# A change to a kernel

A Trainium2 kernel in Tile. Each change is traced through the code before it is run; then its result is given, and at the end why.

## The inputs

From the reference program:

~~~python
D_MODEL = 1024
BATCH = 1
SEQ = 512
DEPTH = 1
N_META = 16
BLOCK = 128
PAD_FRONT = BLOCK - N_META
N_HEADS = 8
QK_NOPE = 64
QK_ROPE = 32
V_DIM = 64
Q_LORA = 256
KV_LORA = 128
ROPE_THETA = 10000.0
ATTN_SCALE = (QK_NOPE + QK_ROPE) ** -0.5
ATTN_WIDTH = N_HEADS * V_DIM
CONV_DIM = 512
CONV_GROUPS = 8
CONV_W = 3
MIX_WIDTH = ATTN_WIDTH + CONV_DIM
IN_COLS = Q_LORA + KV_LORA + QK_ROPE + 3 * CONV_DIM
SPLITS = [Q_LORA, Q_LORA + KV_LORA, Q_LORA + KV_LORA + QK_ROPE,
          Q_LORA + KV_LORA + QK_ROPE + CONV_DIM, Q_LORA + KV_LORA + QK_ROPE + 2 * CONV_DIM]
N_GROUPS = 4
EXPERTS_PER_GROUP = 8
N_EXPERTS = N_GROUPS * EXPERTS_PER_GROUP
TOP_K = 2
D_FF = 256
EPS = 1e-6
NEG_INF = -1e30
kernel_name = "hymba_mla_shortconv_hier_moe"
_drawn_inputs = setup_inputs
def setup_inputs(seed: int = 0) -> dict:
    key = jax.random.key(seed)
    ks = jax.random.split(key, 32)
    f32 = jnp.float32
    def nrm(k, shape, fan_in):
        return jax.random.normal(k, shape, f32) * (fan_in ** -0.5)
    def gain(k, shape):
        return 1.0 + 0.05 * jax.random.normal(k, shape, f32)
    L = DEPTH
    return {
        "x": jax.random.normal(ks[0], (BATCH, SEQ, D_MODEL), f32),
        "positions": jnp.broadcast_to(jnp.arange(SEQ, dtype=jnp.int32), (BATCH, SEQ)),
        "meta_tokens": jax.random.normal(ks[1], (N_META, D_MODEL), f32),
        "pre_mix_norm": gain(ks[2], (L, D_MODEL)),
        "w_in": nrm(ks[3], (L, D_MODEL, IN_COLS), D_MODEL),
        "q_norm": gain(ks[4], (L, Q_LORA)),
        "w_uq": nrm(ks[5], (L, Q_LORA, N_HEADS * (QK_NOPE + QK_ROPE)), Q_LORA),
        "kv_norm": gain(ks[6], (L, KV_LORA)),
        "w_ukv": nrm(ks[7], (L, KV_LORA, N_HEADS * (QK_NOPE + V_DIM)), KV_LORA),
        "conv_w": nrm(ks[8], (L, CONV_W, CONV_DIM), CONV_W),
        "attn_out_norm": gain(ks[9], (L, ATTN_WIDTH)),
        "conv_out_norm": gain(ks[10], (L, CONV_DIM)),
        "w_out": nrm(ks[11], (L, MIX_WIDTH, D_MODEL), MIX_WIDTH),
        "post_mix_norm": gain(ks[12], (L, D_MODEL)),
        "pre_ffn_norm": gain(ks[13], (L, D_MODEL)),
        "w_group_router": nrm(ks[14], (L, D_MODEL, N_GROUPS), D_MODEL),
        "b_group_router": 0.01 * jax.random.normal(ks[15], (L, N_GROUPS), f32),
        "w_expert_router": nrm(ks[16], (L, D_MODEL, N_EXPERTS), D_MODEL),
        "b_expert_router": 0.01 * jax.random.normal(ks[17], (L, N_EXPERTS), f32),
        "w_gate": nrm(ks[18], (L, N_EXPERTS, D_MODEL, D_FF), D_MODEL),
        "w_up": nrm(ks[19], (L, N_EXPERTS, D_MODEL, D_FF), D_MODEL),
        "w_down": nrm(ks[20], (L, N_EXPERTS, D_FF, D_MODEL), D_FF),
        "w_sh_gate": nrm(ks[21], (L, D_MODEL, D_FF), D_MODEL),
        "w_sh_up": nrm(ks[22], (L, D_MODEL, D_FF), D_MODEL),
        "w_sh_down": nrm(ks[23], (L, D_FF, D_MODEL), D_FF),
        "post_ffn_norm": gain(ks[24], (L, D_MODEL)),
    }
def setup_inputs(seed=0):
    import zlib
    import numpy as np
    out = dict(_drawn_inputs(seed))
    spreads = {}
    factors = {'b_group_router': 82.935, 'b_expert_router': 3.627}
    for name, (base, spread) in spreads.items():
        noise = np.random.default_rng([zlib.crc32(name.encode()), seed]).standard_normal(out[name].shape)
        drawn = base * np.exp(spread * noise) if base else spread * noise
        out[name] = __import__('jax').numpy.asarray(drawn.astype(out[name].dtype))
    for name, factor in factors.items():
        out[name] = (out[name] * factor).astype(out[name].dtype)
    return out
~~~

## The kernel

This version passes the check below. Parts that the changes do not touch are left out, as marked.

~~~python
from contextlib import ExitStack
import concourse.bass as bass
import concourse.tile as tile
from concourse import mybir
from concourse.bass import ds
from concourse._compat import with_exitstack
F32 = mybir.dt.float32
F32R = mybir.dt.float32r
BF = mybir.dt.bfloat16
I32 = mybir.dt.int32
AF = mybir.ActivationFunctionType
OP = mybir.AluOpType
# ... lines 13 to 15 left out
P = 128
D = 1024
NT = 4
H = 8
SEQ = 512
# ... lines 21 to 23 left out
NE = 32
NP = NE // 2
CAP = 64
BIG = 65536
NEG = -1.0e30
NSLOT = 24
SW = 2056
# ... lines 31 to 49 stand in the diff
P_ROUTER = 0
P_ROUTE = 1
G_POOL = 3
LAT = 0.13
LAT_FROM_PE = 0.28
LAT_TO_PE = 0.2
GROUPS = ((0, 3), (3, 4))
POOL_M = 4
class Progress:
    def __init__(self):
        self.t = dict.fromkeys(("PE", "DVE", "ACT", "POOL", "SP", "DMA"), 0.0)
        self.seen = {}
    @staticmethod
    def span(ap):
# ... lines 64 to 66 left out
        shape = list(t.shape)
        row = 1
        for q in shape[1:]:
# ... lines 70 to 72 left out
        p0, lo = divmod(int(ap.offset), row)
        hi = lo + 1 + sum(abs(s) * (n - 1) for s, n in dims[1:])
        return ap.name, lo * size, hi * size, p0, p0 + dims[0][1]
    def when(self, ap, write=False, eng="PE"):
        name, lo, hi, p0, p1 = self.span(ap)
        t = 0.0
        for a, b, q0, q1, end, w, e in self.seen.get(name, ()):
            if (w or write) and a < hi and lo < b and q0 < p1 and p0 < q1:
                if e != eng:
                    end += LAT_FROM_PE if e == "PE" else LAT_TO_PE if eng == "PE" else LAT
                elif e != "PE" and not write:
                    end += LAT
                t = max(t, end)
        return t
    def mark(self, ap, end, write, eng=None):
        name, lo, hi, p0, p1 = self.span(ap)
# ... lines 89 to 94 left out
    def cost(self, eng, op, outs, ins):
        n = max(q.free_size() for q in outs + ins)
        psum = any(q.space == bass.MemoryType.PSUM for q in outs + ins)
        if eng == "ACT":
            return 0.06 + n / 1200
        if eng == "POOL":
# ... lines 101 to 105 left out
    def note(self, eng, op, a, k, cost=None):
# ... lines 107 to 109 left out
        outs = [q for q in (k.pop("accum_out", None), k.pop("out", None)) if q is not None]
        a = list(a)
        if not any(True for q in outs if q is not None) or (a and ap(a[0]) and "out" not in k and len(outs) < 2 and op
                                                           not in ("indirect_dma_start",)):
            if a and ap(a[0]):
                outs.append(a.pop(0))
        ins = [q for q in list(a) + list(k.values()) if ap(q)]
        go = self.t[eng]
        for q in ins:
            go = max(go, self.when(q, eng=eng))
        for q in outs:
            go = max(go, self.when(q, True, eng))
        by = "DMA" if "dma" in op else eng
        if "dma" in op:
            self.t[eng] = go + (1.0 if eng == "POOL" else 0.06)
            size = 128 * 4096 if "indirect" in op else max(q.nbytes() for q in outs)
            go = max(self.t["DMA"], go + 1.2)
            self.t["DMA"] = go + size / 360e3
            end = self.t["DMA"] + 0.9 + (GLAT if "indirect" in op else 0.0)
# ... lines 129 to 136 stand in the diff
            self.mark(q, end, True, by)
class Engine:
    def __init__(self, real, name, progress):
        self.real, self.name, self.progress = real, name, progress
    def __getattr__(self, op):
        f = getattr(self.real, op)
        def call(*a, **k):
# ... lines 144 to 148 left out
def hymba_kernel(ctx: ExitStack, tc: tile.TileContext, xT, xmT, x, meta, cpk, pos, wqkv, wconv, wuq, wukv,
                 wout, we, g_mix, g_ffn, g_post, wr, br, out):
    nc = tc.nc
    cp = ctx.enter_context(tc.tile_pool(name="cp", bufs=1))
    wk = ctx.enter_context(tc.tile_pool(name="wk", bufs=2))
    sl = ctx.enter_context(tc.tile_pool(name="sl", bufs=NSLOT))
    pp = ctx.enter_context(tc.tile_pool(name="pp", bufs=NBANK, space=bass.MemoryType.PSUM))
    dr = ctx.enter_context(tc.tile_pool(name="dr", bufs=1, space=bass.MemoryType.DRAM))
    ctx.enter_context(tc.manual_schedule())
    PR = Progress()
    V, S, G, Y = (Engine(e, n, PR) for e, n in ((nc.vector, "DVE"), (nc.scalar, "ACT"), (nc.gpsimd, "POOL"),
                                                (nc.sync, "SP")))
    T = nc.tensor
    class Slots:
        avail = [0.0] * NSLOT
# ... lines 164 to 177 stand in the diff
            if Slots.queue[0][3] and not Slots.queue[0][3]():
# ... lines 179 to 189 stand in the diff
        pump()
    def got(name):
        if name not in Slots.have:
            raise RuntimeError(f"{name} is not loaded: free {len(Slots.avail)}, keep {Slots.keep}")
        return Slots.have.pop(name)
    banks = []
    held = []
    def done(t):
        if t in held:
            return INF
        r = PR.seen.get(t.name, ())
# ... lines 201 to 203 left out
    def bank(name):
        t = pp.tile([P, 512], F32, name=name, tag="ps")
        if len(banks) >= NBANK:
            old = min(banks, key=done)
            assert done(old) < INF, (name, [b.name for b in banks])
            PR.mark(t, done(old), True)
            banks.remove(old)
        banks.append(t)
        return t
    def small(shape, name, dt=F32, bufs=1):
        return wk.tile(shape, dt, name=name, bufs=bufs)
    work = []
    def spawn(gen, prio):
        work.append([prio, len(work), None, gen])
        work.sort(key=lambda w: w[0])
    def run(until=None):
        while work and not (until and until()):
            now = PR.t["PE"]
# ... lines 222 to 237 left out
    def at(*aps):
        return lambda: max(PR.when(a) for a in aps)
    def free_bank(n=1):
        def f():
            if len(banks) + n <= NBANK:
                return 0.0
            return sorted(done(b) for b in banks)[len(banks) + n - NBANK - 1]
        return f
    def room(n):
        return lambda: 0.0 if len(Slots.avail) >= n else INF
    def loaded(*names):
        return lambda: 0.0 if all(n in Slots.have for n in names) else INF
    def flag(d, *names):
        return lambda: 0.0 if all(n in d for n in names) else INF
    def idle(*eng, early=0.5):
        return lambda: max(PR.t[e] for e in eng) - early
    def every(*needs):
        return lambda: max(f() for f in needs)
    def pe(f, cost, o, *ins, **kw):
        f(o, *ins, **kw)
        PR.note("PE", "mm", (o,) + ins, {}, cost)
# ... lines 259 to 262 left out
    def mm3(o, l, r, start=True, stop=True):
        for n, (a, b) in enumerate(HLPAIRS):
# ... lines 265 to 267 left out
    def tr(o, i, idn=None):
        pe(T.transpose, 0.107, o, i, ident if idn is None else idn)
    def copy(o, i):
        n = o.free_size()
        if max(PR.t["ACT"], PR.t["PE"]) + 0.06 + n / 1200 <= max(PR.t["DVE"], PR.t["PE"]) + 0.065 + n / 960:
            S.activation(o, i, AF.Copy)
        else:
            V.tensor_copy(o, i)
# ... lines 276 to 281 stand in the diff
    posi = cp.tile([P, NT], I32, name="posi")
    mt = slot("mt")
    xmr, xmg = (mt[:, D + i * P:D + (i + 1) * P].rearrange("p (k m) -> p k m", k=8) for i in range(2))
    m1 = slot("m1")
    vm, SMs = m1[:, 0:512], m1[:, 512:1024].rearrange("p (c h m) -> p c h m", c=NT, h=8)
    kmT = m1[:, 1024:1280].rearrange("p (h m) -> p h m", h=8)
    junk = m1.bitcast(BF)[:, 2 * 1280:2 * 1280 + D]
    xr = [slot(f"xr{i}") for i in range(2)]
    wq = [slot(f"wq{i}") for i in range(2)]
    for a, b in ((0, 1), (1, 2), (2, 4), (4, 6), (6, 8)):
        i, o = a // 4, a // 4 * 4
        Y.dma_start(wq[i][:, (a - o) * 416:(b - o) * 416], wqkv[:, a * 416:b * 416])
        if a == 0:
            S.dma_start(ck, cpk)
        Y.dma_start(xr[i][:, (a - o) * XW:(b - o) * XW], xT[:, a * XW:b * XW])
        if a == 2:
            Y.dma_start(xmr, xmT.rearrange("p (k m) -> p k m", k=8))
# ... lines 299 to 301 left out
    for q in range(2):
        Y.dma_start(xs[0][:, q * D:(q + 1) * D], x[q * P:(q + 1) * P, :])
    def queue_load(name, src, n=2048, ok=None):
        Slots.queue.append((name, src, n, ok))
    queue_load("conv0", wconv[0], ok=lambda: True)
    pump()
    Y.dma_start(mt[:NMETA, :D], meta)
    Y.dma_start(posi, pos)
    for q in range(2):
        Y.dma_start(xs[1][:, q * D:(q + 1) * D], x[(2 + q) * P:(3 + q) * P, :])
    queue_load("ukv", wukv, 1024, ok=lambda: True)
    queue_load("uq", wuq, ok=lambda: True)
    pump()
    for i in range(1, 6):
        queue_load(f"conv{i}", wconv[i], ok=lambda i=i: cv["m"] >= 2 * i - 4 and "go" in cv)
    for i in (2, 3, 0, 1):
        queue_load(f"out{i}", wout[:, i * 2048:(i + 1) * 2048],
                   ok=lambda i=i: cv["m"] >= OUT_M and (i >= 2 or "mg" in A))
    pairs = [(j, j + NP) for j in range(NP)]
    for g in [(NE,)] + pairs:
# ... lines 322 to 327 stand in the diff
                            :, a // 512, :, a % 512:a % 512 + b - a], 2 * (b - a))
                continue
            for e in g:
                queue_load((e, i), we[e, i])
    jp = small([P, P], "jp", I32)
    G.iota(jp, pattern=[[1, P]], base=0, channel_multiplier=-1)
    onesb = cp.tile([P, P], BF, name="onesb")
    V.memset(onesb, 1.0)
    ident = cp.tile([P, P], F32, name="ident")
    V.tensor_scalar(ident, jp, 0.0, None, op0=OP.is_equal)
    identb = cp.tile([P, P], BF, name="identb")
    V.tensor_copy(identb, ident)
    maskb = cp.tile([P, P], BF, name="maskb")
    V.tensor_scalar(maskb, jp, 0.0, NEG, op0=OP.is_gt, op1=OP.mult)
    upb = cp.tile([P, P], BF, name="upb")
    V.tensor_scalar(upb, jp, 0.0, None, op0=OP.is_gt)
    ones = cp.tile([P, 1], F32, name="ones")
    G.memset(ones, 1.0)
    neghalf = cp.tile([P, 16], F32, name="neghalf")
    G.memset(neghalf, -0.5)
    iot = cp.tile([P, SEQ], F32, name="iot")
    G.iota(iot, pattern=[[1, SEQ]], base=0, channel_multiplier=0, allow_small_or_imprecise_dtypes=True)
    iop = iot[:, 0:P]
    invf = cp.tile([P, 16], F32, name="invf")
    for i in range(16):
        G.memset(invf[:, i:i + 1], float(1.0 / (10000.0 ** (2 * i / 32.0))))
    G.memset(m1[:, 1024:1280], 0.0)
    sgn = cp.tile([P, NE], F32, name="sgn")
    G.memset(sgn[:, :NP], -1.0)
    G.memset(sgn[:, NP:], 1.0)
    desc = cp.tile([P, NE], F32, name="desc")
    G.iota(desc, pattern=[[-1, NE]], base=NE, channel_multiplier=0, allow_small_or_imprecise_dtypes=True)
    val = cp.tile([P, 2, NT, 2], F32, name="val")
# ... lines 361 to 367 left out
    def split_half(raw, q, name, g=None, lo=None):
        t = slot(name, F32R)
        src, hi = raw[:, q * 1024:(q + 1) * 1024], t.bitcast(F32)[:, :1024]
        if g is None:
            S.activation(t[:, :1024], src, AF.Copy)
            lo = lo or (V if PR.t["DVE"] + 1.2 < PR.t["POOL"] + 2.4 else G)
            lo.tensor_tensor(t[:, 1024:2048], src, hi, op=OP.subtract)
        else:
            S.activation(t[:, :1024], src, AF.Copy, scale=g)
            V.scalar_tensor_tensor(t[:, 1024:2048], src, g, hi, op0=OP.mult, op1=OP.subtract)
        return t
# ... lines 379 to 464 left out
        ps = bank("pss")
# ... lines 466 to 589 left out
        ps = bank("pvm")
# ... lines 591 to 674 left out
        ps = bank("psm")
# ... lines 676 to 688 left out
        V.tensor_reduce(nmm, SMs, axis=AX.X, op=OP.max, negate=True)
# ... lines 690 to 700 left out
        ps = bank("pS")
# ... lines 702 to 720 left out
        ps = bank("pT")
# ... lines 722 to 775 left out
        V.tensor_tensor(ac, OUTP[c], ac, op=OP.mult)
# ... lines 777 to 783 left out
        ps = bank("pas")
# ... lines 785 to 790 left out
    mixs = []
# ... lines 792 to 810 left out
    def mix(c):
        return mixs[c // 2][:, (c % 2) * D:(c % 2 + 1) * D]
# ... lines 813 to 837 left out
    late = {}
    def tT(k, a, b):
        return tTs[k // 4][:, (k % 4) * 512 + a:(k % 4) * 512 + b]
    def tt(c):
        return late[f"x{c // 2}"][:, (c % 2) * D:(c % 2 + 1) * D]
    def attn_out_gen(c, mg):
        yield every(flag(wo, *range(4)), flag(cv, ("co", c)), flag(late, f"x{c // 2}"))
        if c:
            yield flag(cv, ("done", c - 1))
        yield at(*mg, *(wo[k] for k in range(4)))
        ss = small([P, 4], "ss", bufs=4)
        m = mix(c)
        for half in range(2):
            yield free_bank()
            ps = bank("pao")
            for k in range(4):
                mm3(ps, [mg[a][:, k * P:(k + 1) * P] for a in range(2)],
                    [wo[k][:, b * 1024 + half * 512:b * 1024 + (half + 1) * 512] for b in range(2)], k == 0, k == 3)
                yield
            yield flag(cv, ("fin", c))
            o = slice(half * 512, (half + 1) * 512)
            V.scalar_tensor_tensor(m[:, o], ps, sst[:, c, 0:1], m[:, o], op0=OP.mult, op1=OP.add)
            S.activation(junk[:, :512], m[:, o], AF.Square, accum_out=ss[:, half:half + 1])
            (V if c + half >= G_POOL else G).tensor_tensor(m[:, o], m[:, o], late["gb"][:, o], op=OP.mult)
        cv["done", c] = True
        if c == NT - 1:
            keep(3)
            rel(*(wo[k] for k in range(4)), *A["mg"])
            rt["rs"], rt["xg"], sh["hs"] = slot("rs"), slot("xg"), slot("hs")
            keep(0)
        spawn(chain_gen(c, ss), 0 if c == NT - 1 else 1)
    def chain_gen(c, ss):
        gb, m = late["gb"], mix(c)
        yield at(ss)
        V.tensor_tensor(ss[:, 2:3], ss[:, 0:1], ss[:, 1:2], op=OP.add)
        rstd(sst[:, c, 1:2], ss[:, 2:3], 1.0 / D)
# ... lines 874 to 879 stand in the diff
        V.scalar_tensor_tensor(tt(c), m, sst[:, c, 2:3], gb[:, D:2 * D], op0=OP.mult, op1=OP.mult)
        Y.dma_start(t_d[c * P:(c + 1) * P, :], tt(c))
        spawn(router_gen(c), 0 if c == NT - 1 else P_ROUTER)
    def router_gen(c):
        for q in range(2):
            yield every(at(tt(c)), free_bank())
# ... lines 886 to 890 left out
        cv["tT", c] = True
        if "lg" not in rt:
            yield free_bank()
            rt["lg"] = bank("plg")
            held.append(rt["lg"])
        ps = rt["lg"][:, c * 36:(c + 1) * 36]
        yield at(*(tT(k, c * P, (c + 1) * P) for k in (0, 4)))
        mm(ps, ones[0:1].to_broadcast([1, P]), brt, start=True, stop=False)
        for k in range(8):
            mm(ps, tT(k, c * P, (c + 1) * P), wrt[:, k * 36:(k + 1) * 36], start=False, stop=k == 7)
# ... lines 901 to 907 stand in the diff
    sh = {}
    def acc(c):
        return sh["out"][c // 2][:, (c % 2) * D:(c % 2 + 1) * D]
    def shared_gen():
        yield every(loaded((NE, 0), (NE, 1)), flag(sh, "hs"))
        w = [got((NE, i)) for i in range(2)]
        hs_ = sh["hs"]
        for c in range(NT):
            yield flag(cv, ("tT", c))
            yield every(at(*w, *(tT(k, c * P, (c + 1) * P) for k in (0, 4))), free_bank(2))
            ps = bank("psh")
            for g in range(4):
                for k in range(8):
                    o = (k % 4) * 512 + (g % 2) * 256 + (g // 2) * P
                    mm(ps[:, g * P:(g + 1) * P], w[k // 4][:, o:o + P], tT(k, c * P, (c + 1) * P),
                       start=(k == 0), stop=(k == 7))
                    yield
            S.activation(hs_[:, c * 512:(c + 1) * 512], ps, AF.Copy)
        yield flag(cv, ("lg", NT - 1))
        rel(*w, *tTs)
        yield every(flag(rt, "exp"), loaded((NE, 2)))
        wd = got((NE, 2))
        hs = hs_[:, :2048].rearrange("p (c f g n) -> p c f g n", c=NT, f=2, g=2)
# ... lines 931 to 937 stand in the diff
                ps = bank("psd")
# ... lines 939 to 946 stand in the diff
    rowp = cp.tile([P, 2, NT], F32, name="rowp")
    rowb = cp.tile([P, 2, NT], F32, name="rowb")
    cnt = cp.tile([P, NE], F32, name="cnt")
    idx = cp.tile([P, NP], I32, name="idx")
# ... lines 951 to 957 stand in the diff
        def tmp(*shape):
            n = 1
            for q in shape:
                n *= q
            v = rs[:, pos_[0]:pos_[0] + n]
            pos_[0] += n
            return v if len(shape) == 1 else v.rearrange(
                "p (a b) -> p a b" if len(shape) == 2 else "p (a b c) -> p a b c",
                **dict(zip("abc", shape[:-1])))
        d4 = desc[:, NE - 4:NE]
        ohp = [tmp(P) for q in range(8)]
        ohj, mvn, mvw = (tmp(2, NT, NP) for _ in range(3))
        m4, gw, dd = tmp(NT), tmp(NT), tmp(NT)
        pps = ptb = None
        for a, b in GROUPS:
            yield flag(cv, ("lg", b - 1))
# ... lines 974 to 978 left out
            def eq(o, src, m, op=OP.is_equal, by=None):
                k = src.shape[2]
                if n == 1 and by is None:
                    V.tensor_scalar(o[:, 0], src[:, 0], m, None, op0=op)
                elif n == 1:
                    V.scalar_tensor_tensor(o[:, 0], src[:, 0], m, by, op0=op, op1=OP.mult)
                else:
                    V.tensor_tensor(o, src, m[:, :, None].to_broadcast([P, n, k]), op=op)
                    if by is not None:
                        V.tensor_tensor(o, o, by[:, None, :].to_broadcast([P, n, k]), op=OP.mult)
            def best(e, x, src, m, by):
                V.tensor_reduce(m, src, axis=AX.X, op=OP.max)
# ... lines 991 to 995 left out
            me, es, mx1, mx2 = tmp(n, NE), tmp(n, NE), tmp(n), tmp(n)
# ... lines 997 to 1045 left out
            if b == NT:
# ... lines 1047 to 1050 left out
                V.tensor_scalar(tok, ptb[:, :NP], float(BIG), None, op0=OP.add)
            V.tensor_reduce(gw[:, c], ge, axis=AX.X, op=OP.add)
            V.scalar_tensor_tensor(gw[:, c], dd[:, c], 1.0, gw[:, c], op0=OP.add, op1=OP.mult)
            V.reciprocal(val[:, 0, c, 1], gw[:, c])
            V.tensor_mul(val[:, 1, c, 1], val[:, 0, c, 1], dd[:, c])
            V.tensor_tensor(mvw[:, :, c], ohj[:, :, c], val[:, :, c, 1:2].to_broadcast([P, 2, n, NP]), op=OP.mult)
            pos_[0] = at0
        yield at(mvw)
        for k in range(2):
            for q in range(NT):
                mm(ptb[:, NP:2 * NP], ohp[k * NT + q], mvw[:, k, q], start=k + q == 0, stop=k + q == NT)
        V.tensor_copy(wgt, ptb[:, NP:2 * NP])
# ... lines 1063 to 1067 left out
        spawn(pairs_gen(), 5)
        yield idle("DVE")
        overflow_tables()
        rel(rs)
    xg, ov = [], {}
    def gather(j):
        G.indirect_dma_start(out=xg[j % 2], out_offset=None, in_=t_d, in_offset=IOA(ap=idx[:, j:j + 1], axis=0),
                             bounds_check=SEQ - 1, oob_is_err=False)
    def xpose(src, dst):
        for q in range(2):
            ps = bank("pxt")
            for k in range(4):
                tr(ps[:, k * P:(k + 1) * P], src[:, (4 * q + k) * P:(4 * q + k + 1) * P])
            S.activation(dst[:, q * 512:(q + 1) * 512], ps, AF.Copy)
# ... lines 1082 to 1094 stand in the diff
        V.tensor_tensor(y[:, D + o.start:D + o.stop], ps, y.bitcast(F32)[:, o], op=OP.subtract)
    def combine(y, sel, o, c):
        ps = bank("pcb")[:, :o.stop - o.start]
# ... lines 1098 to 1107 stand in the diff
    def overflow_tables():
        rs = rt["rs"]
        nt = rs[:, 0:NE]
        t1 = rs[:, NE:2 * NE]
        inc = [rs[:, (2 + q) * NE:(3 + q) * NE] for q in range(2)]
        V.tensor_scalar(nt, cnt, float(CAP), None, op0=OP.is_gt)
        for q in range(1, 4):
            V.tensor_scalar(t1, cnt, float(CAP + 128 * q), None, op0=OP.is_gt)
            V.tensor_add(nt, nt, t1)
        src = nt
        for n, s in enumerate((1, 2, 4, 8, 16)):
            dst = inc[n % 2]
            V.tensor_copy(dst[:, :s], src[:, :s])
            V.tensor_add(dst[:, s:], src[:, s:], src[:, :NE - s])
            src = dst
        base = inc[1]
        V.tensor_sub(base, src, nt)
        novf = cp.tile([P, 1], I32, name="novf")
        V.tensor_copy(novf, src[:, NE - 1:NE])
# ... lines 1127 to 1132 left out
        V.tensor_tensor(b3, itb, src[:, None, :].to_broadcast([P, 16, NE]), op=OP.is_lt)
        V.tensor_tensor(a3, a3, b3, op=OP.mult)
        V.tensor_tensor(a3, a3, iop[:, None, 0:NE].to_broadcast([P, 16, NE]), op=OP.mult)
        ef = rs[:, 1280:1296]
        V.tensor_reduce(ef, a3, axis=AX.X, op=OP.add)
        eid = cp.tile([P, 16], I32, name="eid")
        V.tensor_copy(eid, ef)
        code = cp.tile([P, 8], F32, name="code")
# ... lines 1141 to 1143 left out
        V.tensor_reduce(code, o3, axis=AX.X, op=OP.add)
# ... lines 1145 to 1147 left out
        V.scalar_tensor_tensor(code, code, 128.0, pk8, op0=OP.mult, op1=OP.add)
        V.tensor_scalar(code, code, float(1 - CAP), None, op0=OP.add)
        g8 = rs[:, 1552:1560]
        V.tensor_scalar(g8, pk8, float(CAP), None, op0=OP.is_ge)
# ... lines 1152 to 1154 left out
    def overflow_loop():
        keep(NSLOT)
        n = nc.values_load(ov["novf"][0:1, 0:1], min_val=0, max_val=16)
        with tc.For_i(0, n, 1) as i:
# ... lines 1159 to 1163 left out
            xgo, xto = lx[:, 0:D], lx[:, D:2 * D]
# ... lines 1165 to 1173 left out
            V.tensor_scalar(io, ps[:, 0:1], float(BIG), None, op0=OP.add)
            V.tensor_scalar(em[:, 0:1], ps[:, 0:1], float(BIG), None, op0=OP.add)
            V.tensor_copy(em[:, 1:2], ps[:, 1:2])
            V.tensor_scalar(ov["code"], ov["code"], -128.0, None, op0=OP.add)
            G.indirect_dma_start(out=xgo, out_offset=None, in_=t_d, in_offset=IOA(ap=io, axis=0),
                                 bounds_check=SEQ - 1, oob_is_err=False)
# ... lines 1180 to 1186 left out
            hidden_t(lzf[:, 256:512], lzf[:, 512:768])
            pd = [bank("pod") for _ in range(2)]
            for half in range(2):
                for f in range(2):
                    mm(pd[half], lzf[:, 512 + f * P:512 + (f + 1) * P],
                       w[2][:, half * 1024 + f * 512:half * 1024 + (f + 1) * 512], start=f == 0, stop=f == 1)
            for half in range(2):
                y_out(pd[half], rt["ys"], HALF[half])
            for half in range(2):
# ... lines 1196 to 1202 stand in the diff
        sg, hd, ht = (wk_[:, D + q * 256:D + (q + 1) * 256] for q in range(3))
# ... lines 1204 to 1213 stand in the diff
                        yield every(at(ys), free_bank())
                        combine(ys, sel, HALF[half], c)
            for i in range(2):
                yield every(loaded(*((e, i) for e in es)), free_bank())
                w = [got((e, i)) for e in es]
# ... lines 1219 to 1225 stand in the diff
                if j == OVF_AT and i == 0:
# ... lines 1227 to 1248 stand in the diff
                xpose(xg[(j + 1) % 2], xt_)
            if j + 3 < NP:
                gather(j + 3)
# ... lines 1252 to 1292 stand in the diff
            col2(ps, ht[:, f * P:(f + 1) * P], [w[q][:, f * 512:(f + 1) * 512] for q in range(2)], f == 0, f == 1)
        y_out(ps, rt["ys"], HALF[half])
    def last_gen(es):
        ys, ht = rt["ys"], rt["wk"][:, D + 512:D + 768]
# ... lines 1297 to 1304 stand in the diff
        def square(a, i, c):
            k = i * NT + c
            S.activation(jk[:, :a.free_size()], a, AF.Square, accum_out=ss[:, k:k + 1])
            v = var[i % 2][:, c:c + 1]
            if i:
                V.scalar_tensor_tensor(v, ss[:, k:k + 1], 1.0 / D, var[1 - i % 2][:, c:c + 1], op0=OP.mult, op1=OP.add)
            else:
                V.tensor_scalar(v, ss[:, k:k + 1], 1.0 / D, EPS, op0=OP.mult, op1=OP.add)
            return v
        def post(i, c, o):
            a = acc(c)[:, o]
            yield at(a)
            G.tensor_tensor(tmc(c, o), a, gp[:, o], op=OP.mult)
            square(a, i, c)
        for i, (a, b) in enumerate(PIECES):
            o, n = slice(a, b), b - a
            yield every(loaded(*((e, 2, a) for e in es)), free_bank(2))
            w = [got((e, 2, a)) for e in es]
            last = i == len(PIECES) - 1
            if last:
                yield every(free_bank(NT + 1), at(*(acc(c)[:, o] for c in range(NT))))
                pa = [bank("pca") for c in range(NT)]
                held.extend(pa)
                for c in range(NT):
                    mm(pa[c][:, :n], ident, acc(c)[:, o], start=True, stop=False)
            yield at(*w, ht)
            ps = bank("pdl")
            for f in range(2):
                col2(ps[:, :n], ht[:, f * P:(f + 1) * P], [w[q][:, f * n:(f + 1) * n] for q in range(2)],
                     f == 0, f == 1)
            y_out(ps[:, :n], ys, o)
            rel(*w)
            for c in range(NT):
                yield every(at(ys[:, o], ys[:, D + a:D + b]), free_bank())
                if last:
                    for q in range(2):
                        mm(pa[c][:, :n], sel[:, c * P:(c + 1) * P], ys[:, q * D + a:q * D + b], start=False, stop=q == 1)
                else:
                    combine(ys, sel, o, c)
                    spawn(post(i, c, o), 6)
        for c in range(NT):
            v = square(pa[c][:, :n], i, c)
# ... lines 1347 to 1353 stand in the diff
    spawn(low_gen(), 1)
    spawn(attn_gen(), 2)
    spawn(conv_split_gen(), 2)
    spawn(out_split_gen(), 3)
# ... lines 1358 to 1364 stand in the diff
    import numpy as np
    def cols(w):
        k, n = w.shape
        return np.ascontiguousarray(w.reshape(k // 128, 128, n).transpose(1, 0, 2).reshape(128, -1))
    def feat(g):
        return g.reshape(-1, 128).T
# ... lines 1371 to 1385 left out
    tiles = [cols(w[:, f * 128:(f + 1) * 128]) for f in range(4) for w in (gc, xi, gb)]
    o["wconv"] = np.ascontiguousarray(np.stack([np.concatenate(tiles[2 * n:2 * n + 2], axis=1) for n in range(6)]))
# ... lines 1388 to 1395 left out
    for src, e in ((("w_gate", "w_up", "w_down"), slice(0, 32)), (("w_sh_gate", "w_sh_up", "w_sh_down"), slice(32, 33))):
        g, u, d = (a[n][0] if e.start == 0 else a[n] for n in src)
# ... lines 1398 to 1411 left out
def kernel(**inputs):
# ... lines 1413 to 1420 left out
    for name in _ORDER:
        arrays[f"in_{name}_dram"] = lay[name]
        args.append(nc.dram_tensor(f"in_{name}_dram", lay[name].shape, _mybir.dt.from_np(lay[name].dtype),
                                   kind="ExternalInput").ap())
    args.append(nc.dram_tensor("out_0_dram", (SEQ, D), _mybir.dt.float32, kind="ExternalOutput").ap())
# ... lines 1426 to 1429 left out
~~~

## The check

Each version is built for the chip and then run in the instruction-level simulator with its race detector on. The run must end, and the outputs must be finite and agree with the reference within bounds. A version can fail by a data race, a semaphore race, a deadlock, NaN or inf, wrong values, a read of memory that it has not written, or a refusal by the build. The simulator fills memory that was never written with NaN and refuses most reads of bytes that still belong to an earlier tile. Tile gives a tile its slot at its first write; tiles of one tag take their slots in the order in which the code first writes them, while other ready work may be reordered; a deadlock over slots is found when the kernel is built.

## Change 1, to the kernel above

~~~diff
--- before.py
+++ after.py
@@ -31,19 +31,13 @@
 OVF_AT = 5
 HLPAIRS = ((0, 0), (0, 1), (1, 0))
 INF = float("inf")
-LOG = 0
 NBANK = 8
-TRACE = None
 WARM = 20
 AHEAD = 2
 OUT_M = 8
 K_WO = 1
 CONV_FIRST = 10
 GLAT = 9.0
-DSPLIT = ()
-RES = 0
-D_LATE = 0.5
-P_SHARED = 8
 W_IDLE = 3.0
 LOOK = 3
 PIECES = ((0, 512), (512, 768), (768, 1024))
@@ -129,8 +123,6 @@
         else:
             end = go + (self.cost(eng, op, outs, ins) if cost is None else cost)
             self.t[eng] = end
-        if TRACE is not None:
-            TRACE.append((eng, op, outs[-1].name, go, end))
         for q in ins:
             self.mark(q, end, False, by)
         for q in outs:
@@ -164,14 +156,10 @@
         keep = NSLOT
         queue = []
         have = {}
-    def log(what):
-        if LOG:
-            print(f"{PR.t['PE']:7.1f} {len(Slots.avail):3d} {Slots.keep:3d} {what} {len(Slots.have)}")
     def slot(name, dt=F32):
         assert Slots.avail, (name, list(Slots.have))
         t = sl.tile([P, SW], dt, name=name, tag="w")
         PR.mark(t, Slots.avail.pop(0), True)
-        log("+ " + name)
         return t
     def pump():
         while Slots.queue and len(Slots.avail) > (Slots.keep if Slots.queue[0][3] is None else 1):
@@ -179,11 +167,10 @@
                 break
             name, src, n, _ = Slots.queue.pop(0)
             t = slot(f"ld {name}")
-            Y.dma_start(t[:, :n] if len(src.shape) == 2 else t[:, :n].rearrange("p (f d) -> p f d", f=2), src)
+            Y.dma_start(t[:, :n] if len(src.shape) == 2 else t[:, :n].rearrange("p (q d) -> p q d", q=2), src)
             Slots.have[name] = t
     def rel(*tiles):
         Slots.avail += [PR.last(t) for t in tiles]
-        log(f"- {len(tiles)}")
         pump()
     def keep(n):
         Slots.keep = n
@@ -276,6 +263,7 @@
     cv = {"m": 0}
     rt = {}
     t_d = dr.tile([SEQ, D], F32, name="t_d")
+    h_d = dr.tile([SEQ, D], F32, name="h_d")
     XW = 514
     ck = cp.tile([P, cpk.shape[1]], F32, name="ck")
     G_PRE, G_Q, G_KV, G_AO, G_CO, C_W = 0, 8, 10, 11, 15, 19
@@ -322,6 +310,8 @@
         for i in range(3):
             if g == pairs[-1] and i == 2:
                 queue_load("gp", g_post[None, :].to_broadcast([P, D]), D)
+                for q in range(2):
+                    queue_load(f"hb{q}", h_d[q * 256:(q + 1) * 256, :].rearrange("(q p) d -> p q d", p=P))
                 for a, b in PIECES:
                     for e in g:
                         queue_load((e, 2, a), we[e, 2].rearrange("p (h f n) -> p h f n", h=2, f=2)[
@@ -874,6 +864,7 @@
         yield at(sst[:, c, 1:2], m)
         V.scalar_tensor_tensor(m, m, sst[:, c, 1:2], tt(c), op0=OP.mult, op1=OP.add)
         S.activation(junk, m, AF.Square, accum_out=ss[:, 3:4])
+        Y.dma_start(h_d[c * P:(c + 1) * P, :], m)
         yield at(ss[:, 3:4])
         rstd(sst[:, c, 2:3], ss[:, 3:4], 1.0 / D)
         yield at(sst[:, c, 2:3])
@@ -901,7 +892,7 @@
         cv["lg", c] = True
         if c == NT - 1:
             keep(4)
-            rel(*late.values(), m1)
+            rel(*late.values(), *mixs, m1)
             rt["wk"], rt["ys"] = slot("wk"), slot("ys", F32R)
             sh["out"] = [slot(f"sho{i}") for i in range(2)]
             keep(0)
@@ -931,7 +922,7 @@
         for f in range(2):
             S.activation(hs[:, :, f, 0], hs[:, :, f, 0], AF.Silu)
             V.tensor_tensor(hs[:, :, f, 1], hs[:, :, f, 1], hs[:, :, f, 0], op=OP.mult)
-        yield every(at(hs_, wd), flag(sh, "acc"))
+        yield at(hs_, wd)
         for c in range(NT):
             for half in range(2):
                 yield free_bank(2)
@@ -939,8 +930,7 @@
                 for f in range(2):
                     mm(ps, hs[:, c, f, 1], wd[:, half * 1024 + f * 512:half * 1024 + (f + 1) * 512],
                        start=f == 0, stop=f == 1)
-                o = acc(c)[:, half * 512:(half + 1) * 512]
-                V.tensor_tensor(o, ps, o, op=OP.add)
+                copy(acc(c)[:, half * 512:(half + 1) * 512], ps)
         rel(hs_, wd)
         sh["done"] = True
     oh = cp.tile([P, 2, NT, NE], BF, name="oh")
@@ -951,7 +941,6 @@
     tok = cp.tile([P, NP], F32, name="tok")
     wgt = cp.tile([P, NP], F32, name="wgt")
     sel = cp.tile([P, SEQ], F32R, name="sel")
-    hts = cp.tile([P, 512], F32R, name="hts")
     def route():
         yield flag(rt, "rs", "lg")
         rs, pos_ = rt["rs"], [0]
@@ -1082,13 +1071,11 @@
     def hidden(ps, w, sg, hd):
         S.activation(sg, ps[:, :256], AF.Silu)
         V.scalar_tensor_tensor(hd, sg, w, ps[:, 256:], op0=OP.mult, op1=OP.mult)
-    def hidden_t(hd, ht, lo=None):
+    def hidden_t(hd, ht):
         ps = bank("pht")
         for f in range(2):
             tr(ps[:, f * P:(f + 1) * P], hd[:, f * P:(f + 1) * P])
         S.activation(ht, ps[:, :256], AF.Copy)
-        if lo is not None:
-            V.tensor_tensor(lo, ps[:, :256], ht.bitcast(F32), op=OP.subtract)
     HALF = [slice(half * 512, (half + 1) * 512) for half in range(2)]
     def y_out(ps, y, o):
         S.activation(y[:, o], ps, AF.Copy)
@@ -1098,10 +1085,7 @@
         for a in range(2):
             mm(ps, sel[:, c * P:(c + 1) * P], y[:, a * D + o.start:a * D + o.stop], start=a == 0, stop=a == 1)
         t = acc(c)[:, o]
-        if "acc" in sh:
-            V.tensor_tensor(t, ps, t, op=OP.add)
-        else:
-            copy(t, ps)
+        V.tensor_tensor(t, ps, t, op=OP.add)
     def col2(ps, l, r, start, stop):
         for q in range(2):
             cols(ps[q * 64:(q + 1) * 64], l[:, q * 64:(q + 1) * 64], r[q], 2, start=start, stop=stop)
@@ -1196,7 +1180,7 @@
                 for c in range(NT):
                     combine(rt["ys"], sel, HALF[half], c)
             rel(*w, lx, lzf)
-        keep(RES)
+        keep(0)
     def pairs_gen():
         ys, wk_ = rt["ys"], rt["wk"]
         xt_ = wk_[:, :D]
@@ -1204,10 +1188,8 @@
         yield every(at(xg[0]), free_bank(2))
         xpose(xg[0], xt_)
         gather(2)
-        keep(RES)
         for j, es in enumerate(pairs):
             ps = None
-            cv["j"] = j
             if j == NP - 1:
                 for half in range(2):
                     for c in range(NT):
@@ -1219,7 +1201,6 @@
                 yield at(*w, xt_)
                 if ps is None:
                     ps = bank("pgu")
-                    dsplit(j)
                 for k in range(4):
                     col2(ps, xt_[:, (4 * i + k) * P:(4 * i + k + 1) * P],
                          [w[q][:, k * 512:(k + 1) * 512] for q in range(2)], i + k == 0, i + k == 4)
@@ -1227,22 +1208,18 @@
                     keep(5)
                 rel(*w)
             hidden(ps, wgt[:, j:j + 1], sg, hd)
-            if j == NP - 2:
+            if j == 1:
                 yield flag(sh, "done")
             if j and j not in (OVF_AT + 1, NP - 1):
                 for c in range(NT):
                     yield every(at(ys), free_bank())
                     combine(ys, sel, HALF[0], c)
             yield every(at(hd), free_bank())
-            if (j, 0, 0) in dws:
-                hidden_t(hd, hts[:, :256], hts[:, 256:])
-            else:
-                hidden_t(hd, ht)
+            hidden_t(hd, ht)
             if j and j not in (OVF_AT + 1, NP - 1):
                 for c in range(NT):
                     yield free_bank()
                     combine(ys, sel, HALF[1], c)
-                sh["acc"] = True
             V.tensor_scalar(sel, iot, tok[:, j:j + 1], None, op0=OP.is_equal)
             if j + 1 < NP:
                 yield every(at(xg[(j + 1) % 2]), free_bank(2))
@@ -1252,41 +1229,18 @@
             if j == NP - 1:
                 spawn(last_gen(es), 5)
                 return
-            if (j, 0, 0) in dws:
-                for half in range(2):
-                    yield every(flag(dws, (j, 0, half), (j, 1, half)), free_bank(2))
-                    w = [dws.pop((j, q, half)) for q in range(2)]
-                    yield at(*w, hts)
-                    ps = bank("pdn")
-                    for f in range(2):
-                        for n, (a, b) in enumerate(HLPAIRS):
-                            col2(ps, hts[:, a * 256 + f * P:a * 256 + (f + 1) * P],
-                                 [t[:, b * D + f * 512:b * D + (f + 1) * 512] for t in w], f + n == 0, f == 1 and n == 2)
-                    y_out(ps, ys, HALF[half])
-                    rel(*w)
-            else:
-                yield every(loaded(*((e, 2) for e in es)), free_bank(2))
-                w = [got((e, 2)) for e in es]
-                yield at(*w, ht)
-                for half in range(2):
-                    down(half, ht, [t[:, half * D:(half + 1) * D] for t in w])
-                rel(*w)
+            yield every(loaded(*((e, 2) for e in es)), free_bank(2))
+            w = [got((e, 2)) for e in es]
+            yield at(*w, ht)
+            for half in range(2):
+                down(half, ht, [t[:, half * D:(half + 1) * D] for t in w])
+            rel(*w)
             if j == OVF_AT:
                 for half in range(2):
                     for c in range(NT):
                         yield every(at(ys), free_bank())
                         combine(ys, sel, HALF[half], c)
                 overflow_loop()
-    dws = {}
-    def dsplit(j):
-        n = [(e, 2) for e in pairs[j]]
-        if (j not in DSPLIT or len(Slots.avail) < 3 or any(q not in Slots.have for q in n) or
-                max(PR.when(Slots.have[q]) for q in n) > PR.t["PE"] + D_LATE):
-            return
-        for q in range(2):
-            for half in range(2):
-                dws[j, q, half] = split_half(Slots.have[n[q]], half, "dw")
-            rel(got(n[q]))
     def down(half, ht, w):
         ps = bank("pdn")
         for f in range(2):
@@ -1297,8 +1251,8 @@
         ss, rf = small([P, len(PIECES) * NT], "ssf"), small([P, NT], "rf")
         var = [small([P, NT], "var", bufs=2) for _ in range(2)]
         jk = small([P, 512], "jk", BF)
-        yield every(loaded("gp"), room(2))
-        gp = got("gp")
+        yield every(loaded("gp", "hb0", "hb1"), room(2))
+        gp, hb = got("gp"), [got("hb0"), got("hb1")]
         tm = [slot(f"tm{q}") for q in range(2)]
         def tmc(c, o=slice(0, D)):
             return tm[c // 2][:, c % 2 * D:(c % 2 + 1) * D][:, o]
@@ -1347,7 +1301,7 @@
             V.tensor_tensor(tmc(c, o), pa[c][:, :n], gp[:, o], op=OP.mult)
             G.tensor_tensor(rf[:, c:c + 1], v, neghalf[:, 0:1], op=OP.pow)
         for c in range(NT):
-            h = mix(c)
+            h = hb[c // 2][:, c % 2 * D:(c % 2 + 1) * D]
             V.scalar_tensor_tensor(h, tmc(c), rf[:, c:c + 1], h, op0=OP.mult, op1=OP.add)
             Y.dma_start(out[c * P:(c + 1) * P, :], h)
     spawn(r_gen(), 0)
@@ -1358,7 +1312,7 @@
     spawn(conv_gen(), 6)
     spawn(conv_out_gen(), 3)
     spawn(route(), P_ROUTE)
-    spawn(shared_gen(), P_SHARED)
+    spawn(shared_gen(), 8)
     run()
     return None
 def _layout(i):
~~~

### Trace

1. The diff in order.
   - Constants `LOG`, `TRACE`, `DSPLIT`, `RES`, `D_LATE`, `P_SHARED` go, with the trace append and the `log` calls.
   - `pump` renames the letters of its rearrange.
   - `h_d`, a DRAM tile [512, 1024] fp32, is new.
   - `hb0` and `hb1` join the load queue after `gp`.
   - `chain_gen` stores `m` to `h_d`.
   - `router_gen` at c = 3 also releases `*mixs` (2 slots of tag "w").
   - `shared_gen` drops `flag(sh, "acc")` and copies into `acc` instead of adding.
   - `hts`, `dws`, `dsplit`, the `lo` output and the high/low down branch go.
   - `combine` always adds.
   - `keep(RES)` goes at the start of the pairs and becomes `keep(0)` after the overflow loop.
   - The `flag(sh, "done")` wait moves from j = 14 to j = 1.
   - `last_gen` waits for and takes `hb0` and `hb1`, and the final residual comes from them.

2. Removed names. `DSPLIT = ()` made `dsplit` return at once, so `dws` stayed empty and every `(j, 0, 0) in dws` was false. The surviving branch is the one that always ran. `RES` was 0 and `P_SHARED` was 8, so both literals match. No printed line reads `LOG`, `TRACE`, `cv["j"]`, `dws` or `hts` after the change. Left-out lines could, but nothing printed suggests it.

3. Does the removed `keep(RES)` leave a non-zero reserve? `router_gen` ends its c = 3 block with `keep(0)`, and `attn_out_gen` ends its own, earlier block the same way. `pairs_gen` is spawned by `route`, whose last group waits for `("lg", 3)`. That flag is set just before the router's block, with no yield in between. Any `keep` in the left-out lines of `route` cannot be judged. On the printed lines the reserve is already 0.

4. Who initialises `acc`? Formerly the j = 1 combine copied and `shared_gen` added later. Now `shared_gen` does `copy(acc(c)[...], ps)` for 4 values of c and 2 halves, which covers all 4 × 1024 columns of `sh["out"]`, and then sets `sh["done"]`. Could a combine read `acc` before that?
   - j = 0: `if j and ...` is false, so no combine runs; `down` writes `ys`.
   - j = 1: `yield flag(sh, "done")` stands before `combine(ys, sel, HALF[0], c)`.
   - j = 5: the HALF combines and `overflow_loop` come after j = 1. j = 6 skips its combine, as before.
   - j = 15 combines at its top, and `last_gen` follows.
   Every `V.tensor_tensor(t, ps, t)` is therefore traced after the copies. Nothing reads NaN here and nothing is overwritten.

5. Does the j = 1 wait close a circle of generators? `shared_gen` needs `(NE, 0)`, `(NE, 1)`, `hs`, the `tT` flags, `("lg", 3)`, `rt["exp"]`, `(NE, 2)` and two banks. The old need of `sh["acc"]`, which j = 1 produced, would have been a circle, and it is gone. The queue is built from `[(NE,)] + pairs`, so `(NE, 2)` leaves it before any pair weight. If j = 1 has its weights, `(NE, 2)` is loaded or being loaded. The setter of `rt["exp"]` is left out. The old code needed it for a `done` that j = 14 awaited. Could it be set only between j = 1 and j = 14? The printed body of `pairs_gen` sets no such key, and the name points to routing work. The two banks: `pgu` has been read by `hidden` when the wait begins, so it has a finite `done`. Only `held` banks are infinite, and `last_gen` has not yet extended that list. The wait can be met.

6. The copy's operands: PSUM fp32 in, SBUF fp32 out, on ScalarE or VectorE, both of which may read PSUM. The later add takes one PSUM input and one SBUF input, and the Trainium skill (PSUM) allows VectorE at most one tensor input from PSUM. The sum is the same apart from its order.

7. Is the value stored to `h_d` the final residual? `V.scalar_tensor_tensor(m, m, sst, tt(c), ...)` gives m = m·r + x. The Square pass only reads `m`, and the next vector op that takes `m` writes `tt(c)`, not `m`. The old `last_gen` read this same `mix(c)`. The store is traced after the write of `m`, and the next write of those bytes is by a later tile in the slot, which must wait for the release that depends on every accessor, the DMA included.

8. Are all `mixs` accesses traced before the release in `router_gen(3)`? The `chain_gen(c)` instances read `m`. Chain 3 is finished, since it spawned the router. Could chain 2 still be pending? `attn_out_gen` is serial through `("done", c - 1)`, but the chains are separate, and chain 3 has priority 0 against 1 for the others. The old block already released `late.values()`, and `tt(2)` is written in chain 2 by the instruction that makes its last read of `m`. The router also writes `tT` from `tt(2)`. So the mix tiles are finished strictly earlier than tiles already released there. The modelled clock moves a little through the extra store, but only SP and DMA times change in a chain that waits on vector, scalar and GpSimd results. Chain 2 was spawned before the whole of attention output 3, some 48 matmuls, so this order has wide room.

9. Slot count at that block: `late` holds x0, x1 and gb, which with `m1` makes 4, and with `mixs` 6. `keep(4)` lets `pump` take queue entries only while more than 4 are free. Then wk, ys, sho0 and sho1 take 4, and `keep(0)` releases the rest. The assert in `slot` holds.

10. The reload. `h_d[q * 256:(q + 1) * 256, :].rearrange("(q p) d -> p q d", p=P)` has shape [128, 2, 1024]. The destination `t[:, :2048]` viewed with q = 2 has the same shape, and 2048 ≤ 2056. Element (p, a, d) is row q·256 + a·128 + p. `last_gen` reads `hb[c // 2][:, c % 2 * D:...]`, which for c = 3 is hb1, second half, rows 384 to 511. The store for c = 3 wrote rows 384 to 511. The piece loads, also 3-D, work with the renamed letters.

11. Could the reload be issued before the stores? The slice is formed early, but `Y.dma_start` is traced only in `pump`. Ahead of `hb0` stand 3 shared loads, 15 × 6 pair loads, 4 more and `gp`. With 24 slots these drain only as pairs release tiles, long after chain 3. The Trainium skill (DMA) states that two DMAs on one queue are not ordered and that the reader needs the writer's completion semaphore. `h_d` comes from `dr.tile`, so Tile tracks that read after write and inserts the wait, as it does for the gathers from `t_d`. The model's `span` affects estimated time, not synchronisation.

12. Slots at the tail. Held: wk, ys, two sho and one xg, 5 in all. Then gp, hb0 and hb1 make 8, six piece tiles 14, two tm tiles 16, out of 24. The old version held the two mix tiles throughout, so the peak does not rise. `room(2)` is met once the queue is empty. SP order: each load's slot is freed by instructions traced earlier, so no load waits on something behind it.

13. The tail writes `h` in place on `hb` and then stores it. The vector op follows the load through tile tracking, and `out` rows are distinct. Removing `hts` only shrinks SBUF. `h_d` is 2 MiB of DRAM.

14. Weighing. No certain fault appears. The riskiest new access is the residual's round trip through `h_d` with the early release of `mixs`; it is closed by the store standing before the last read of `m` in the chain, and by tracked dependencies on a DRAM tile. Next comes the wait at j = 1, closed by the removal of `flag(sh, "acc")` and the queue order. What remains is left-out code using a removed name or setting a reserve. The version is expected to pass.

Verdict before the run: it passes the check (chance of passing: 86 in 100).

### Result

The version passed the check.

## Why change 1 passed

A near version deadlocked:

~~~text
DeadlockException: Deadlock detected!
Tile pov_3236 (needed by I-3197, BassTileLoopBlock from kernel.py::1158) is waiting for a slot of tag 'ps' of pool 'pp' (bufs=8); only 1 of that tag's slots is held (by psh_2576), but this control-flow block can't start until as many are free as its body uses.
If the tiles on a line above must be live at the same time, raise bufs= for their tag or give some of them another tag.
  line 1426, in kernel: with _tile.TileContext(nc) as tc:
~~~

From that version to this one (the hunks that bear on the fault; 18 others are left out):

~~~diff
--- before.py
+++ after.py
@@ -41,8 +39,4 @@
 CONV_FIRST = 10
 GLAT = 9.0
-DSPLIT = tuple(range(15))
-RES = 3
-D_LATE = 0.5
-P_SHARED = 8
 W_IDLE = 3.0
 LOOK = 3
@@ -932,5 +923,5 @@
             S.activation(hs[:, :, f, 0], hs[:, :, f, 0], AF.Silu)
             V.tensor_tensor(hs[:, :, f, 1], hs[:, :, f, 1], hs[:, :, f, 0], op=OP.mult)
-        yield every(at(hs_, wd), flag(sh, "acc"))
+        yield at(hs_, wd)
         for c in range(NT):
             for half in range(2):
@@ -940,6 +931,5 @@
                     mm(ps, hs[:, c, f, 1], wd[:, half * 1024 + f * 512:half * 1024 + (f + 1) * 512],
                        start=f == 0, stop=f == 1)
-                o = acc(c)[:, half * 512:(half + 1) * 512]
-                V.tensor_tensor(o, ps, o, op=OP.add)
+                copy(acc(c)[:, half * 512:(half + 1) * 512], ps)
         rel(hs_, wd)
         sh["done"] = True
@@ -1099,8 +1086,5 @@
             mm(ps, sel[:, c * P:(c + 1) * P], y[:, a * D + o.start:a * D + o.stop], start=a == 0, stop=a == 1)
         t = acc(c)[:, o]
-        if "acc" in sh:
-            V.tensor_tensor(t, ps, t, op=OP.add)
-        else:
-            copy(t, ps)
+        V.tensor_tensor(t, ps, t, op=OP.add)
     def col2(ps, l, r, start, stop):
         for q in range(2):
@@ -1228,5 +1209,5 @@
                 rel(*w)
             hidden(ps, wgt[:, j:j + 1], sg, hd)
-            if j == NP - 2:
+            if j == 1:
                 yield flag(sh, "done")
             if j and j not in (OVF_AT + 1, NP - 1):
@@ -1235,13 +1216,9 @@
                     combine(ys, sel, HALF[0], c)
             yield every(at(hd), free_bank())
-            if (j, 0, 0) in dws:
-                hidden_t(hd, hts[:, :256], hts[:, 256:])
-            else:
-                hidden_t(hd, ht)
+            hidden_t(hd, ht)
             if j and j not in (OVF_AT + 1, NP - 1):
                 for c in range(NT):
                     yield free_bank()
                     combine(ys, sel, HALF[1], c)
-                sh["acc"] = True
             V.tensor_scalar(sel, iot, tok[:, j:j + 1], None, op0=OP.is_equal)
             if j + 1 < NP:
~~~

The place that could most easily break is `overflow_loop()` at j = `OVF_AT` = 5. By the near version's message, a control-flow block cannot start until as many slots of the tag are free as its body uses. The loop draws its banks from the 8 of tag 'ps'.

`shared_gen` takes `bank("psh")` and yields inside its k loop, before `S.activation(hs_[...], ps, AF.Copy)` empties the bank. If the loop is traced at such a yield, the bank's remaining matmuls and its reader come behind the loop, so it is never freed.

The near version named exactly that: `pov_3236` waits, and the holder is `psh_2576`. There `yield flag(sh, "done")` stood only at `j == NP - 2`, 14, after the loop at 5. Nothing printed made `shared_gen` finish first. `DSPLIT = tuple(range(15))` and `RES = 3` likely moved the modelled schedule.

Now `if j == 1: yield flag(sh, "done")` ends `shared_gen`, with every `psh` and `psd` bank read, before j = 5. That wait is possible because `flag(sh, "acc")` is gone and `shared_gen` writes `acc` first, by `copy`, while `combine` always adds.

The kernel before the change also waited only at 14. With `DSPLIT = ()` and `RES = 0` it passed, so likely only its schedule protected it.

On a chip. No chip run of this version is shown, and a pass in the simulator leaves that open.

The trace in hindsight. Steps 4 and 5 decided the forecast: `acc` is written before it is read, and the j = 1 wait forms no circle. The trace did not reach the loop's need for free banks with a `psh` group half done, so it missed what the moved wait protects.

Step 8, "some 48 matmuls": false. Two halves, 4 values of k and 3 `HLPAIRS` give 24. Step 11, "Ahead of `hb0` stand 3 shared loads, 15 × 6 pair loads, 4 more and `gp`": that is 98, but 12 earlier entries (6 conv, `ukv`, `uq`, 4 out) bring the entries queued ahead of `hb0` to 110.

Steps 3, 5 and 12 leaned on left-out lines: a reserve set in `route`, the setter of `rt["exp"]`, and `xg` in one slot. The pass settles that no deadlock follows from the first two. Step 5's "Only `held` banks are infinite" is not supported by the print either: lines 201 to 203, the rest of `done`, are left out.

To carry over. When a generator-scheduled kernel emits a Tile loop whose body needs all of a tag's slots, check that every other generator that can yield with a tile of that tag unread is forced to have those tiles read before the loop, by a flag or by code order and not by modelled timing.
